# A change to a kernel

A Trainium2 kernel in Tile. Each change is traced through the code before it is run; then its result is given, and at the end why.

## The inputs

From the reference program:

~~~python
D_MODEL = 1024
BATCH = 1
SEQ = 256
DEPTH = 2
N_MIXERS = 2
N_RG_LAYERS = (DEPTH + 1) // 2
N_NSA_LAYERS = DEPTH // 2
RMS_EPS = 1e-6
D_FF = 4 * D_MODEL
D_RNN = D_MODEL
RG_BLOCKS = 4
RG_BLOCK_W = D_RNN // RG_BLOCKS
CONV_W = 4
RG_C = 8.0
N_HEADS = 16
HEAD_DIM = D_MODEL // N_HEADS
N_KV_GROUPS = 4
HEADS_PER_GROUP = N_HEADS // N_KV_GROUPS
CMP_LEN = 32
CMP_STRIDE = 16
CMP_RATIO = CMP_LEN // CMP_STRIDE
SLC_LEN = 64
N_SELECT = 16
WINDOW = 512
Q_BLOCK = 128
Q_COLS = N_HEADS * HEAD_DIM
KV_COLS = N_KV_GROUPS * HEAD_DIM
GATE_COLS = 3 * N_HEADS
NSA_IN_COLS = Q_COLS + 6 * KV_COLS + GATE_COLS
ALIBI_MAX = 8.0
NEG_INF = -1e30
FORCE_BONUS = 1e4
kernel_name = 'hybrid_rglru_nsa_trunk'
~~~

The reference program's inputs, by name, type and shape:

~~~text
x: float32 [1, 256, 1024]
norm_mix: float32 [2, 1024]
norm_ffn: float32 [2, 1024]
norm_final: float32 [1024]
rg_w_in: float32 [1, 1024, 2048]
rg_conv_w: float32 [1, 4, 1024]
rg_conv_b: float32 [1, 1024]
rg_w_a: float32 [1, 4, 256, 256]
rg_b_a: float32 [1, 1024]
rg_w_x: float32 [1, 4, 256, 256]
rg_b_x: float32 [1, 1024]
rg_lambda: float32 [1, 1024]
rg_w_out: float32 [1, 1024, 1024]
nsa_w_in: float32 [1, 1024, 2608]
nsa_b_gate: float32 [1, 48]
nsa_pe_k: float32 [1, 32, 64]
nsa_pe_v: float32 [1, 32, 64]
nsa_w1_k: float32 [1, 2048, 64]
nsa_w2_k: float32 [1, 64, 64]
nsa_w1_v: float32 [1, 2048, 64]
nsa_w2_v: float32 [1, 64, 64]
nsa_w_out: float32 [1, 1024, 1024]
mlp_w_up: float32 [2, 1024, 4096]
mlp_w_down: float32 [2, 4096, 1024]
~~~

## The kernel

This version passes the check below.

~~~python
from contextlib import ExitStack
import numpy as np
import concourse.bass as bass
import concourse.tile as tile
from concourse import mybir
from concourse._compat import with_exitstack
F32 = mybir.dt.float32
F32R = mybir.dt.float32r
AF = mybir.ActivationFunctionType
OP = mybir.AluOpType
AX = mybir.AxisListType
PSUM = bass.MemoryType.PSUM
P = 128
S = 256
D = 1024
KC = D // P
NF = 32
NH = 16
NEG = -1e30
EPS = 1e-6
NVCOL = 560
NB = 15
NCP = 16
V_GM, V_GF, V_GL = 0, 16, 32
V_CW, V_CB, V_BA, V_BX, V_LAM = 40, 72, 80, 88, 96
V_PEK, V_PEV, V_BG = 104, 120, 136
V_N = 184
C_ID, C_D0, C_D1, C_DC, C_MC, C_BM, C_QS, C_SL = 0, 128, 256, 512, 544, 576, 584, 592
C_N = 608
def weight_pieces():
    order = []
    for m in range(4):
        order.append(("in", 8 + m))
    order.append(("gate", 0))
    order += [("in", 12), ("in", 13), ("gate", 1), ("in", 14), ("in", 15), ("gate", 2),
              ("in", 0), ("in", 1), ("gate", 3)]
    order += [("in", m) for m in range(2, 8)]
    order += [("out", m) for m in range(8)]
    order += mlp_pieces(0)
    order += [("ck", 0), ("ck", 1), ("cv", 0), ("cv", 1), ("ks", 0), ("kw", 0), ("w1k", 0)]
    order += [("v", i) for i in range(4)]
    order += [("w1v", 0)]
    order += [("q", m) for m in range(4)]
    order += [("ks", 1), ("kw", 1)]
    order += [("q", m) for m in range(4, 8)]
    order += [("o0", m) for m in range(4)]
    order += [("o1", m) for m in range(4)]
    order += mlp_pieces(1)
    return order
def mlp_pieces(i):
    return [("up%d" % i, m) for m in range(NF)] + [("dn%d" % i, m * 4 + j) for m in range(8) for j in range(4)]
def piece_cols(name):
    return 2 * NVCOL if name == "v" else 1024
@with_exitstack
def trunk_kernel(ctx: ExitStack, tc: tile.TileContext, x_in, vec_in, const_in, w2_in, wts, out):
    nc = tc.nc
    ctx.enter_context(tc.manual_schedule())
    pe, dve, act, pool = nc.tensor, nc.vector, nc.scalar, nc.gpsimd
    consts = ctx.enter_context(tc.tile_pool(name="consts", bufs=1))
    xpool = ctx.enter_context(tc.tile_pool(name="xres", bufs=1))
    hpool = ctx.enter_context(tc.tile_pool(name="hsplit", bufs=1))
    raw = ctx.enter_context(tc.tile_pool(name="raw", bufs=5))
    wsp = ctx.enter_context(tc.tile_pool(name="wsplit", bufs=7))
    spool = ctx.enter_context(tc.tile_pool(name="stats", bufs=1))
    order = weight_pieces()
    offs = np.concatenate([[0], np.cumsum([P * piece_cols(n) for n, _ in order])]).tolist()
    state = {"dma": 0, "split": 0, "get": 0}
    raws, ready = {}, {}
    WMAX = 2 * NVCOL
    def issue():
        i = state["dma"]
        if i >= len(order):
            return
        n = piece_cols(order[i][0])
        t = raw.tile([P, WMAX], F32, name="raw", tag="raw")
        nc.sync.dma_start(t[:, :n], wts[offs[i]:offs[i + 1]].rearrange("(p n) -> p n", p=P))
        raws[i] = t
        state["dma"] += 1
    def split(lo_eng=None):
        i = state["split"]
        if i >= len(order):
            return
        while state["dma"] <= min(i + 4, len(order) - 1):
            issue()
        n = piece_cols(order[i][0])
        r = raws.pop(i)
        hi = wsp.tile([P, WMAX], F32R, name="whi", tag="whi")
        lo = wsp.tile([P, WMAX], F32R, name="wlo", tag="wlo")
        act.copy(hi[:, :n], r[:, :n])
        (lo_eng or dve).tensor_tensor(lo[:, :n], r[:, :n], hi[:, :n].bitcast(F32), op=OP.subtract)
        ready[i] = (hi, lo)
        state["split"] += 1
    def get(name, idx):
        i = state["get"]
        assert order[i] == (name, idx), (order[i], name, idx)
        state["get"] += 1
        return ready.pop(i)
    def mm3(ps, wh, wl, xh, xl, start, stop):
        pe.matmul(ps, wh, xh, start=start, stop=False)
        pe.matmul(ps, wh, xl, start=False, stop=False)
        pe.matmul(ps, wl, xh, start=False, stop=stop)
    vec = consts.tile([P, V_N], F32, name="vec")
    nc.scalar.dma_start(vec, vec_in)
    xt = xpool.tile([P, KC, S], F32, name="xt")
    nc.scalar.dma_start(xt, x_in)
    cst = consts.tile([P, C_N], F32, name="cst")
    nc.gpsimd.dma_start(cst, const_in)
    w2raw = consts.tile([64, 192], F32, name="w2raw")
    nc.gpsimd.dma_start(w2raw, w2_in)
    ones = consts.tile([P, P], F32, name="ones")
    pool.memset(ones, 1.0)
    epst = consts.tile([P, 1], F32, name="epst")
    pool.memset(epst, EPS)
    hh = hpool.tile([P, KC, S], F32R, name="hh")
    hl = hpool.tile([P, KC, S], F32R, name="hl")
    acc = spool.tile([P, S], F32, name="acc")
    rstd = spool.tile([P, S + 2], F32, name="rstd")
    def chunk_stats(m):
        if m == 0:
            pool.tensor_tensor(acc, xt[:, 0], xt[:, 0], op=OP.mult)
        else:
            sq = spool.tile([P, S], F32, name="sq", tag="sq", bufs=2)
            pool.tensor_tensor(sq, xt[:, m], xt[:, m], op=OP.mult)
            pool.tensor_tensor(acc, acc, sq, op=OP.add)
    def chunk_h(m, gcol):
        g = vec[:, gcol + m:gcol + m + 1]
        act.activation(hh[:, m], xt[:, m], AF.Identity, scale=g)
        dve.scalar_tensor_tensor(hl[:, m], xt[:, m], g, hh[:, m].bitcast(F32), op0=OP.mult, op1=OP.subtract)
    def stats_mm(ps, natural=False):
        pe.matmul(ps[:, :S], ones, acc, start=True, stop=True)
        if natural:
            for i in range(2):
                pe.matmul(ps[:, S + i:S + i + 1], acc[:, i * P:(i + 1) * P], ones[:, 0:1], start=True, stop=True)
    def stats_fin(ps, natural=False):
        n = S + 2 if natural else S
        act.activation(rstd[:, :n], ps[:, :n], AF.Sqrt, bias=epst, scale=1.0 / D)
        dve.reciprocal(rstd[:, :n], rstd[:, :n])
    rs = rstd[:, :S]
    def proj(z, name, idx, kk=None, after_first=None):
        wh, wl = get(name, idx)
        for k in range(KC):
            w = slice(k * P, (k + 1) * P)
            mm3(z, wh[:, w], wl[:, w], hh[:, k], hl[:, k], k == 0, k == KC - 1)
    def residual(z, m):
        dve.tensor_tensor(xt[:, m], xt[:, m], z, op=OP.add)
    for _ in range(4):
        issue()
    for k in range(KC):
        chunk_stats(k)
        chunk_h(k, V_GM)
        if k == 1:
            split()
    for _ in range(4):
        split()
    with ExitStack() as ph:
        rg = ph.enter_context(tc.tile_pool(name="rg", bufs=1))
        tmp = ph.enter_context(tc.tile_pool(name="rgtmp", bufs=2))
        zps = ph.enter_context(tc.tile_pool(name="rgz", bufs=6, space=PSUM))
        sps = ph.enter_context(tc.tile_pool(name="rgs", bufs=1, space=PSUM))
        lam = vec[:, V_LAM:V_LAM + 8]
        sp = rg.tile([P, 8], F32, name="sp")
        nsp = rg.tile([P, 8], F32, name="nsp")
        e8 = rg.tile([P, 8], F32, name="e8")
        s8 = rg.tile([P, 8], F32, name="s8")
        s2 = rg.tile([P, 8], F32, name="s2")
        ac = rg.tile([P, 8], F32, name="ac")
        dve.scalar_tensor_tensor(e8, lam, -1.0, lam, op0=OP.mult, op1=OP.max)
        act.activation(e8, e8, AF.Exp, scale=-1.0)
        dve.tensor_scalar(s8, e8, 2.0, None, op0=OP.add)
        dve.reciprocal(s8, s8)
        dve.tensor_tensor(s8, s8, e8, op=OP.mult)
        dve.tensor_tensor(s2, s8, s8, op=OP.mult)
        NT = 9
        dve.tensor_scalar(ac, s2, 1.0 / (2 * NT + 1), 1.0 / (2 * NT - 1), op0=OP.mult, op1=OP.add)
        for j in range(NT - 2, -1, -1):
            dve.tensor_tensor(ac, ac, s2, op=OP.mult)
            dve.tensor_scalar(ac, ac, 1.0 / (2 * j + 1), None, op0=OP.add)
        dve.tensor_tensor(ac, ac, s8, op=OP.mult)
        dve.tensor_scalar(sp, lam, -1.0, 0.0, op0=OP.mult, op1=OP.max)
        dve.scalar_tensor_tensor(sp, ac, 2.0, sp, op0=OP.mult, op1=OP.add)
        dve.tensor_scalar(nsp, sp, -8.0, None, op0=OP.mult)
        dve.tensor_scalar(sp, sp, 8.0, None, op0=OP.mult)
        st = sps.tile([P, 512], F32, name="st", tag="st")
        r_t, i_t, t_t, a_t, y_t = ({} for _ in range(5))
        xb, xbh, xbl = {}, {}, {}
        def rtile(d, key, name, bufs=8, dt=F32):
            d[key] = rg.tile([P, S], dt, name=name, tag=name, bufs=bufs)
            return d[key]
        def xb_chunk(m):
            z = zps.tile([P, S], F32, name="z", tag="z")
            proj(z, "in", 8 + m)
            if m == 0:
                stats_mm(st)
                stats_fin(st)
            split()
            xp = tmp.tile([P, S + 3], F32, name="xp", tag="xp")
            pool.memset(xp[:, :3], 0.0)
            dve.tensor_tensor(xp[:, 3:], z, rs, op=OP.mult)
            c = rtile(xb, m, "xb", bufs=4)
            cw = lambda i: vec[:, V_CW + i * 8 + m:V_CW + i * 8 + m + 1]
            act.activation(c, xp[:, 3:], AF.Identity, bias=vec[:, V_CB + m:V_CB + m + 1], scale=cw(3))
            for i in range(3):
                dve.scalar_tensor_tensor(c, xp[:, i:i + S], cw(i), c, op0=OP.mult, op1=OP.add)
            hi, lo = rtile(xbh, m, "xbh", dt=F32R), rtile(xbl, m, "xbl", dt=F32R)
            act.copy(hi, c)
            dve.tensor_tensor(lo, c, hi.bitcast(F32), op=OP.subtract)
        def gate_block(b):
            wh, wl = get("gate", b)
            for mo in range(2):
                m = 2 * b + mo
                for which in range(2):
                    z = zps.tile([P, S], F32, name="z", tag="z")
                    for k in range(2):
                        o = ((which * 2 + mo) * 2 + k) * P
                        mm3(z, wh[:, o:o + P], wl[:, o:o + P], xbh[2 * b + k], xbl[2 * b + k], k == 0, k == 1)
                    if which == 0:
                        act.activation(rtile(r_t, m, "r", bufs=8), z, AF.Sigmoid, bias=vec[:, V_BA + m:V_BA + m + 1])
                    else:
                        act.activation(rtile(i_t, m, "i"), z, AF.Sigmoid, bias=vec[:, V_BX + m:V_BX + m + 1])
                pool.tensor_tensor(i_t[m], i_t[m], xb[m], op=OP.mult)
                act.activation(rtile(t_t, m, "t"), r_t[m], AF.Tanh, scale=sp[:, m:m + 1])
            split()
        def lru_exp(ms):
            for m in ms:
                a_t[m] = r_t[m]
                act.activation(a_t[m], r_t[m], AF.Exp, scale=nsp[:, m:m + 1])
            for m in ms:
                a2 = tmp.tile([P, S], F32, name="a2", tag="a2")
                act.activation(a2, a_t[m], AF.Square)
                dve.scalar_tensor_tensor(t_t[m], a2, 1.0, t_t[m], op0=OP.add, op1=OP.mult)
        def lru_scan(ms):
            for m in ms:
                act.activation(t_t[m], t_t[m], AF.Sqrt)
            for m in ms:
                dve.tensor_tensor(i_t[m], i_t[m], t_t[m], op=OP.mult)
                dve.tensor_tensor_scan(t_t[m], a_t[m], i_t[m], 0.0, op0=OP.mult, op1=OP.add)
        def y_chunk(m):
            z = zps.tile([P, S], F32, name="z", tag="z")
            proj(z, "in", m)
            split()
            dve.tensor_tensor(rtile(y_t, m, "y"), z, rs, op=OP.mult)
        ph_, pl_ = {}, {}
        def y_gelu(ms):
            for m in ms:
                act.activation(y_t[m], y_t[m], AF.Gelu_apprx_tanh)
            for m in ms:
                pool.tensor_tensor(y_t[m], y_t[m], t_t[m], op=OP.mult)
                hi, lo = rtile(ph_, m, "xbh", dt=F32R), rtile(pl_, m, "xbl", dt=F32R)
                act.copy(hi, y_t[m])
                dve.tensor_tensor(lo, y_t[m], hi.bitcast(F32), op=OP.subtract)
        for m in range(4):
            xb_chunk(m)
        gate_block(0)
        xb_chunk(4)
        xb_chunk(5)
        gate_block(1)
        xb_chunk(6)
        xb_chunk(7)
        gate_block(2)
        y_chunk(0)
        y_chunk(1)
        gate_block(3)
        lru_exp(range(8))
        y_chunk(2)
        lru_scan(range(8))
        for m in range(3, 8):
            y_chunk(m)
            if m == 4:
                y_gelu(range(0, 4))
        y_gelu(range(4, 8))
        for m in range(8):
            z = zps.tile([P, S], F32, name="z", tag="z")
            wh, wl = get("out", m)
            for k in range(KC):
                w = slice(k * P, (k + 1) * P)
                mm3(z, wh[:, w], wl[:, w], ph_[k], pl_[k], k == 0, k == KC - 1)
            split()
            residual(z, m)
            chunk_h(m, V_GF)
            chunk_stats(m)
    def mlp(layer, epilogue):
        with ExitStack() as ph:
            up = ph.enter_context(tc.tile_pool(name="up%d" % layer, bufs=1))
            tmp = ph.enter_context(tc.tile_pool(name="mtmp%d" % layer, bufs=2))
            zps = ph.enter_context(tc.tile_pool(name="mz%d" % layer, bufs=6, space=PSUM))
            sps = ph.enter_context(tc.tile_pool(name="ms%d" % layer, bufs=1, space=PSUM))
            uh = [up.tile([P, S], F32R, name="uh", tag="uh", bufs=NF) for _ in range(NF)]
            ul = [up.tile([P, S], F32R, name="ul", tag="ul", bufs=NF) for _ in range(NF)]
            st = sps.tile([P, 512], F32, name="st", tag="st")
            for m in range(NF):
                z = zps.tile([P, S], F32, name="z", tag="z")
                proj(z, "up%d" % layer, m)
                if m == 0:
                    stats_mm(st)
                    stats_fin(st)
                split()
                t = tmp.tile([P, S], F32, name="t", tag="t")
                dve.scalar_tensor_tensor(t, z, 0.0, rs, op0=OP.max, op1=OP.mult)
                u = tmp.tile([P, S], F32, name="u", tag="u")
                act.activation(u, t, AF.Square)
                act.activation(uh[m], t, AF.Square)
                dve.tensor_tensor(ul[m], u, uh[m].bitcast(F32), op=OP.subtract)
            for m in range(8):
                z = zps.tile([P, S], F32, name="z", tag="z")
                for j in range(4):
                    wh, wl = get("dn%d" % layer, m * 4 + j)
                    for k in range(8):
                        w = slice(k * P, (k + 1) * P)
                        mm3(z, wh[:, w], wl[:, w], uh[j * 8 + k], ul[j * 8 + k],
                            j == 0 and k == 0, j == 3 and k == 7)
                    split()
                residual(z, m)
                epilogue(m)
    def to_mix(m):
        chunk_h(m, V_GM + 8)
        chunk_stats(m)
    mlp(0, to_mix)
    with ExitStack() as ph:
        at = ph.enter_context(tc.tile_pool(name="at", bufs=1))
        fps = ph.enter_context(tc.tile_pool(name="fz", bufs=2, space=PSUM))
        kh = at.tile([P, 4, 2 * S + NCP], F32R, name="kh")
        kl = at.tile([P, 4, 2 * S + NCP], F32R, name="kl")
        pool.memset(kl.bitcast(F32), 0.0)
        vh = at.tile([P, 2, 2, S], F32R, name="vh")
        vl = at.tile([P, 2, 2, S], F32R, name="vl")
        gts = at.tile([P, 2, NH, 3], F32, name="gts")
        bdh = [at.tile([P, 512], F32R, name="bdh%d" % p) for p in range(2)]
        bdl = [at.tile([P, 512], F32R, name="bdl%d" % p) for p in range(2)]
        identf = cst[:, C_ID:C_ID + P]
        idr = at.tile([P, P], F32R, name="idr")
        dmr = at.tile([P, P + S], F32R, name="dmr")
        act.copy(idr, identf)
        act.copy(dmr, cst[:, C_D0:C_D0 + P + S])
        sa = [None] * 8
        sb = [None] * 8
        def qchunk(c, z):
            t = at.tile([P, S], F32, name="qt", tag="t", bufs=2)
            dve.scalar_tensor_tensor(t, z, cst[:, C_QS + c:C_QS + c + 1], rs, op0=OP.mult, op1=OP.mult)
            a = sa[c] = at.tile([P, S], F32R, name="sa", tag="sa", bufs=6)
            b = sb[c] = at.tile([P, S], F32R, name="sb", tag="sb", bufs=6)
            act.copy(a[:64], t[:64])
            act.copy(b[64:], t[64:])
            dve.tensor_tensor(a[64:], t[:64], a[:64].bitcast(F32), op=OP.subtract)
            dve.tensor_tensor(b[:64], t[64:], b[64:].bitcast(F32), op=OP.subtract)
        def kchunk(gp, br, z):
            t = at.tile([P, S], F32, name="kt", tag="t", bufs=2)
            dve.tensor_tensor(t, z, rs, op=OP.mult)
            cs = slice(br * S, (br + 1) * S)
            for hf in range(2):
                own, oth = slice(hf * 64, hf * 64 + 64), slice(64 - hf * 64, 128 - hf * 64)
                g = gp * 2 + hf
                act.copy(kh[own, g, cs], t[own])
                act.copy(kh[oth, g, cs], t[own])
                dve.tensor_tensor(kl[own, g, cs], t[own], kh[own, g, cs].bitcast(F32), op=OP.subtract)
        with ExitStack() as pre:
            ct = pre.enter_context(tc.tile_pool(name="ct", bufs=1))
            pps = pre.enter_context(tc.tile_pool(name="pre_ps", bufs=1, space=PSUM))
            st = pps.tile([P, 512], F32, name="st", tag="m", bufs=2)
            ZW = 62
            def compress_z(zf, gp, z):
                for hf in range(2):
                    g = gp * 2 + hf
                    own = slice(hf * 64, hf * 64 + 64)
                    dst = zf[:, g * NB:(g + 1) * NB].rearrange("p n l -> p (n l)")
                    dve.tensor_tensor(dst[:64], z[own, :240], rs[own, :240], op=OP.mult)
                    dve.tensor_tensor(dst[64:], z[own, 16:], rs[own, 16:], op=OP.mult)
            def compress_split(which, zf):
                pecol = V_PEK if which == 0 else V_PEV
                pool.tensor_copy(zf[:, 60], vec[:, pecol:pecol + 16])
                pool.memset(zf[:, 61], 0.0)
                zh = ct.tile([P, ZW, 16], F32R, name="zh", tag="zh%d" % which)
                zl = ct.tile([P, ZW, 16], F32R, name="zl", tag="zl%d" % which)
                act.copy(zh, zf)
                dve.tensor_tensor(zl, zf, zh.bitcast(F32), op=OP.subtract)
                return zh, zl
            def compress_mm(which, zh, zl):
                wh, wl = get("w1k" if which == 0 else "w1v", 0)
                hp = pps.tile([64, 512], F32, name="hp", tag="m", bufs=2)
                for l in range(16):
                    w = slice(l * 64, (l + 1) * 64)
                    mm3(hp[:, :ZW], wh[:, w], wl[:, w], zh[:, :, l], zl[:, :, l], l == 0, l == 15)
                split()
                cb = ct.tile([64, 2], F32, name="cb", tag="cb%d" % which)
                dve.tensor_copy(cb, hp[:, 60:62])
                hid = ct.tile([64, 4, NCP], F32, name="hid", tag="hid%d" % which)
                pool.memset(hid, 0.0)
                act.activation(hid[:, :, :NB], hp[:, :60].rearrange("p (g n) -> p g n", g=4),
                               AF.Gelu_apprx_tanh, bias=cb[:, 0:1])
                return hid
            w2h = ct.tile([64, 192], F32R, name="w2h")
            w2l = ct.tile([64, 192], F32R, name="w2l")
            act.copy(w2h, w2raw)
            dve.tensor_tensor(w2l, w2raw, w2h.bitcast(F32), op=OP.subtract)
            def kc_out(hid):
                h_h = ct.tile([64, 4 * NCP], F32R, name="hkh")
                h_l = ct.tile([64, 4 * NCP], F32R, name="hkl")
                hf_ = hid.rearrange("p g n -> p (g n)")
                act.copy(h_h, hf_)
                dve.tensor_tensor(h_l, hf_, h_h.bitcast(F32), op=OP.subtract)
                o = pps.tile([P, 4 * NCP], F32, name="kco", tag="m", bufs=2)
                mm3(o, w2h[:, :P], w2l[:, :P], h_h, h_l, True, True)
                o4 = o.rearrange("p (g n) -> p g n", g=4)
                act.copy(kh[:, :, 2 * S:], o4)
                for hf in range(2):
                    own = slice(hf * 64, hf * 64 + 64)
                    dve.tensor_tensor(kl[own, hf::2, 2 * S:], o4[own, hf::2],
                                      kh[own, hf::2, 2 * S:].bitcast(F32), op=OP.subtract)
            def vc_out(hid):
                rep = ct.tile([64, 4, 4, NCP], F32R, name="hvh")
                repl = ct.tile([64, 4, 4, NCP], F32R, name="hvl")
                hb = hid[:, :, None, :].to_broadcast([64, 4, 4, NCP])
                for g in range(4):
                    hb = hid[:, g, None, :].to_broadcast([64, 4, NCP])
                    act.copy(rep[:, g], hb)
                    dve.tensor_tensor(repl[:, g], hb, rep[:, g].bitcast(F32), op=OP.subtract)
                for p in range(2):
                    lh = rep[:, 2 * p:2 * p + 2].rearrange("p g c n -> p (g c n)")
                    ll = repl[:, 2 * p:2 * p + 2].rearrange("p g c n -> p (g c n)")
                    o = pps.tile([P, 64], F32, name="vco", tag="m", bufs=2)
                    mm3(o, lh, ll, w2h[:, P:], w2l[:, P:], True, True)
                    bd = ct.tile([P, 8, 64], F32, name="bd", tag="bd")
                    dve.tensor_tensor(bd, o[:, None, :].to_broadcast([P, 8, 64]),
                                      cst[:, C_BM:C_BM + 8, None].to_broadcast([P, 8, 64]), op=OP.mult)
                    bf = bd.rearrange("p j e -> p (j e)")
                    act.copy(bdh[p], bf)
                    dve.tensor_tensor(bdl[p], bf, bdh[p].bitcast(F32), op=OP.subtract)
            zks = []
            for i, nm in enumerate(("ck", "cv")):
                zf = ct.tile([P, ZW, 16], F32, name="zf", tag="zf")
                for gp in range(2):
                    z = fps.tile([P, S], F32, name="z", tag="z")
                    proj(z, nm, gp)
                    if i == 0 and gp == 0:
                        stats_mm(st, True)
                        stats_fin(st, True)
                    split()
                    compress_z(zf, gp, z)
                zks.append(compress_split(i, zf))
            zk, zv = zks
            for br, nm in enumerate(("ks", "kw")):
                z = fps.tile([P, S], F32, name="z", tag="z")
                proj(z, nm, 0)
                split()
                kchunk(0, br, z)
            hid_k = compress_mm(0, *zk)
            vz = [[pps.tile([P, 512], F32, name="vz", tag="vz%d%d" % (h, b)) for b in range(2)] for h in range(2)]
            for i in range(4):
                wh, wl = get("v", i)
                for kk in range(2):
                    k = 2 * i + kk
                    for h in range(2):
                        ts_ = slice(h * P, (h + 1) * P)
                        for b, (c0, n) in enumerate(((0, S + 48), (S + 48, S))):
                            ws = slice(kk * NVCOL + c0, kk * NVCOL + c0 + n)
                            ps = vz[h][b][:, :n]
                            pe.matmul(ps, hh[:, k, ts_], wh[:, ws], start=(k == 0), stop=False)
                            pe.matmul(ps, hh[:, k, ts_], wl[:, ws], start=False, stop=False)
                            pe.matmul(ps, hl[:, k, ts_], wh[:, ws], start=False, stop=(k == KC - 1))
                split()
                if i == 0:
                    kc_out(hid_k)
            for h in range(2):
                rc = rstd[:, S + h:S + h + 1]
                dve.scalar_tensor_tensor(gts[:, h].rearrange("p a b -> p (a b)"), vz[h][0][:, S:S + 48], rc,
                                         vec[:, V_BG:V_BG + 48], op0=OP.mult, op1=OP.add)
                for b in range(2):
                    act.activation(vh[:, h, b], vz[h][b][:, :S], AF.Identity, scale=rc)
                    dve.scalar_tensor_tensor(vl[:, h, b], vz[h][b][:, :S], rc, vh[:, h, b].bitcast(F32),
                                             op0=OP.mult, op1=OP.subtract)
            gflat = gts.rearrange("p h a b -> p (h a b)")
            hid_v = compress_mm(1, *zv)
            act.activation(gflat, gflat, AF.Sigmoid)
            for c in range(4):
                z = fps.tile([P, S], F32, name="z", tag="z")
                proj(z, "q", c)
                if c == 0:
                    vc_out(hid_v)
                split()
                qchunk(c, z)
        at2 = ph.enter_context(tc.tile_pool(name="at2", bufs=1))
        s0p = ph.enter_context(tc.tile_pool(name="s0p", bufs=1, space=PSUM))
        s1p = ph.enter_context(tc.tile_pool(name="s1p", bufs=1, space=PSUM))
        app = ph.enter_context(tc.tile_pool(name="app", bufs=1, space=PSUM))
        oh = [at2.tile([P, S], F32R, name="oh", tag="oh", bufs=8) for _ in range(8)]
        ol = [at2.tile([P, S], F32R, name="ol", tag="ol", bufs=8) for _ in range(8)]
        pch, pcl = [None, None], [None, None]
        heads = [(p, c, hf) for p in range(2) for c in range(4) for hf in range(2)]
        pt_, pth_, ptl_ = {}, {}, {}
        def cmp_softmax(p):
            sc = app.tile([P, 8, 2, NCP], F32, name="sc", tag="ct")
            for c in range(4):
                for hf in range(2):
                    x = (sb if hf else sa)[4 * p + c]
                    g = 2 * p + hf
                    for qc in range(2):
                        o = sc[:, hf * 4 + c, qc]
                        qs = slice(qc * P, (qc + 1) * P)
                        pe.matmul(o, x[:, qs], kh[:, g, 2 * S:], start=True, stop=False)
                        pe.matmul(o, x[:, qs], kl[:, g, 2 * S:], start=False, stop=True)
            s = at2.tile([P, 8, 2, NCP], F32, name="cs", tag="cs", bufs=1)
            dc = cst[:, None, C_DC:C_DC + 32].to_broadcast([P, 8, 32])
            mc = cst[:, None, C_MC:C_MC + 32].to_broadcast([P, 8, 32])
            sl = cst[:, C_SL + 8 * p:C_SL + 8 * p + 8, None].to_broadcast([P, 8, 32])
            f3 = lambda t: t.rearrange("p j q n -> p j (q n)")
            f2 = lambda t: t.rearrange("p j q n -> p (j q) n")
            dve.tensor_tensor(f3(s), f3(sc), dc, op=OP.add)
            mx = at2.tile([P, 16], F32, name="cmx", tag="cmx", bufs=1)
            dve.tensor_reduce(mx, f2(s), axis=AX.X, op=OP.max)
            dve.tensor_tensor(f2(s), f2(s), mx[:, :, None].to_broadcast([P, 16, NCP]), op=OP.subtract)
            dve.tensor_tensor(f3(s), f3(s), sl, op=OP.mult)
            act.activation(f3(s), f3(s), AF.Exp)
            dve.tensor_tensor(f3(s), f3(s), mc, op=OP.mult)
            dve.tensor_reduce(mx, f2(s), axis=AX.X, op=OP.add)
            dve.tensor_scalar(mx, mx, 1e-30, None, op0=OP.max)
            dve.reciprocal(mx, mx)
            for g in range(2):
                h0 = (2 * p + g) * 4
                dve.tensor_tensor(mx[:, g * 8:(g + 1) * 8].rearrange("p (c q) -> p c q", c=4),
                                  mx[:, g * 8:(g + 1) * 8].rearrange("p (c q) -> p c q", c=4),
                                  gts[:, :, h0:h0 + 4, 0].rearrange("p q c -> p c q"), op=OP.mult)
            sq_ = at2.tile([P, 2, 8, NCP], F32, name="cs2", tag="cs2", bufs=1)
            for qc in range(2):
                dve.tensor_tensor(sq_[:, qc], s[:, :, qc],
                                  mx.rearrange("p (j q) -> p j q", q=2)[:, :, qc, None].to_broadcast([P, 8, NCP]),
                                  op=OP.mult)
            return sq_
        def cmp_transpose(p, sq_):
            ct_ = app.tile([P, S], F32, name="ctp", tag="ct")
            for qc in range(2):
                pe.transpose(ct_[:, qc * P:(qc + 1) * P], sq_[:, qc].rearrange("p j n -> p (j n)"), identf)
            pch[p] = at2.tile([P, S], F32R, name="pch", tag="pch", bufs=1)
            pcl[p] = at2.tile([P, S], F32R, name="pcl", tag="pcl", bufs=1)
            act.copy(pch[p], ct_)
            dve.tensor_tensor(pcl[p], ct_, pch[p].bitcast(F32), op=OP.subtract)
        def scores(s):
            p, c, hf = heads[s]
            g = 2 * p + hf
            h = g * 4 + c
            slope = float(2.0 ** (-8.0 * (h + 1) / 16))
            x = (sb if hf else sa)[4 * p + c]
            mx = at2.tile([P, 8], F32, name="mx", tag="mx", bufs=2)
            sm = at2.tile([P, 8], F32, name="sm", tag="sm", bufs=2)
            pt = at2.tile([P, 6 * P], F32, name="pt", tag="pt", bufs=2)
            pt_[s] = (pt, sm, h)
            for qc in range(2):
                nk = (qc + 1) * P
                sp_ = (s1p if qc else s0p).tile([P, 2, nk], F32, name="s%d" % qc, tag="s")
                qs = slice(qc * P, (qc + 1) * P)
                krow = lambda t, r: t[r, g, :2 * S].rearrange("p (b k) -> p b k", b=2)[:, :, :nk]
                dm = dmr[:, qc * P:qc * P + nk]
                pe.matmul(sp_, x[:, qs], krow(kh, slice(0, P)), start=True, stop=False)
                pe.matmul(sp_, x[:, qs], krow(kl, slice(0, P)), start=False, stop=False)
                pe.matmul(sp_, idr, dm[:, None, :].to_broadcast([P, 2, nk]), start=False, stop=True)
                mq = mx[:, 2 * qc:2 * qc + 2]
                dve.tensor_reduce(mq, sp_, axis=AX.X, op=OP.max)
                dve.tensor_scalar(mq, mq, -slope, None, op0=OP.mult)
                for b in range(2):
                    o = (qc * 2 * P) + b * nk
                    act.activation(pt[:, o:o + nk], sp_[:, b], AF.Exp, bias=mx[:, 2 * qc + b:2 * qc + b + 1],
                                   scale=slope, accum_out=sm[:, 2 * qc + b:2 * qc + b + 1])
        def rescale(s):
            pt, sm, h = pt_[s]
            dve.tensor_scalar(sm[:, :4], sm[:, :4], 1e-30, None, op0=OP.max)
            dve.reciprocal(sm[:, :4], sm[:, :4])
            s2_ = sm[:, :4].rearrange("p (q b) -> p q b", q=2)
            dve.tensor_tensor(s2_, s2_, gts[:, :, h, 1:3], op=OP.mult)
            for qc in range(2):
                nk = (qc + 1) * P
                v = pt[:, qc * 2 * P:qc * 2 * P + 2 * nk].rearrange("p (b k) -> p b k", b=2)
                pool.tensor_tensor(v, v, sm[:, 2 * qc:2 * qc + 2, None].to_broadcast([P, 2, nk]), op=OP.mult)
        def transposes(s):
            pt, _, _ = pt_.pop(s)
            pth_[s], ptl_[s] = [], []
            for b in range(2):
                tp = app.tile([P, 3 * P], F32, name="tp", tag="tp%d" % b)
                for i, o in enumerate((b * P, 2 * P + b * S, 2 * P + b * S + P)):
                    pe.transpose(tp[:, i * P:(i + 1) * P], pt[:, o:o + P], identf)
                hi = at2.tile([P, 3 * P], F32R, name="pth", tag="pth", bufs=4)
                lo = at2.tile([P, 3 * P], F32R, name="ptl", tag="ptl", bufs=4)
                act.copy(hi, tp)
                dve.tensor_tensor(lo, tp, hi.bitcast(F32), op=OP.subtract)
                pth_[s].append(hi)
                ptl_[s].append(lo)
        def pv(s):
            p, c, hf = heads[s]
            g = 2 * p + hf
            j = hf * 4 + c
            cc = 4 * p + c
            o = app.tile([64, S], F32, name="o", tag="o")
            b64 = slice(j * 64, (j + 1) * 64)
            mm3(o, bdh[p][:, b64], bdl[p][:, b64], pch[p], pcl[p], True, False)
            gs = slice(g * 64, (g + 1) * 64)
            for b in range(2):
                hi, lo = pth_[s][b], ptl_[s][b]
                mm3(o, vh[:, 0, b, gs], vl[:, 0, b, gs], hi[:, :S], lo[:, :S], False, False)
                mm3(o[:, P:], vh[:, 1, b, gs], vl[:, 1, b, gs], hi[:, S:], lo[:, S:], False, b == 1)
            own = slice(hf * 64, hf * 64 + 64)
            act.copy(oh[cc][own], o)
            dve.tensor_tensor(ol[cc][own], o, oh[cc][own].bitcast(F32), op=OP.subtract)
        fillers = []
        def add_proj(name, idx, done):
            box = {}
            def part(i):
                def run():
                    if i == 0:
                        box["w"] = get(name, idx)
                        box["z"] = fps.tile([P, S], F32, name="z", tag="z")
                    wh, wl = box["w"]
                    for k in (2 * i, 2 * i + 1):
                        w = slice(k * P, (k + 1) * P)
                        mm3(box["z"], wh[:, w], wl[:, w], hh[:, k], hl[:, k], k == 0, k == KC - 1)
                    if i == 3:
                        split()
                        done(box["z"])
                return run
            fillers.extend(part(i) for i in range(4))
        for br, nm in enumerate(("ks", "kw")):
            add_proj(nm, 1, lambda z, br=br: kchunk(1, br, z))
        for c in range(4, 8):
            add_proj("q", c, lambda z, c=c: qchunk(c, z))
        obox = {}
        def out_part(half, m, done):
            def part(i):
                def run():
                    key = (half, m // 2)
                    if key not in obox:
                        obox[key] = get("o%d" % half, m // 2)
                    if i == 0:
                        obox["z"] = fps.tile([P, S], F32, name="z", tag="z")
                    wh, wl = obox[key]
                    for kk in (2 * i, 2 * i + 1):
                        o = (m % 2) * 512 + kk * P
                        k = half * 4 + kk
                        mm3(obox["z"], wh[:, o:o + P], wl[:, o:o + P], oh[k], ol[k], kk == 0, kk == 3)
                    if i == 1:
                        if m % 2:
                            split()
                        done(obox["z"])
                return run
            return [part(0), part(1)]
        late = []
        for m in range(8):
            late += out_part(0, m, lambda z, m=m: residual(z, m))
        def fill(n):
            for _ in range(n):
                if fillers:
                    fillers.pop(0)()
        sqs = {}
        sqs[0] = cmp_softmax(0)
        quota = {**{s: 3 for s in range(8)}, **{s: 2 for s in range(10, 18)}}
        for s in range(19):
            if s < 16:
                scores(s)
            nf = quota.get(s, 0)
            if s == 10:
                fillers += late
            fill((nf + 1) // 2)
            if s == 0:
                cmp_transpose(0, sqs[0])
            if s == 8:
                sqs[1] = cmp_softmax(1)
            if 1 <= s <= 16:
                transposes(s - 1)
            fill(nf // 2)
            if s == 9:
                cmp_transpose(1, sqs[1])
            if 2 <= s <= 17:
                pv(s - 2)
            if s < 16:
                rescale(s)
        fill(99)
        for m in range(8):
            for f in out_part(1, m, lambda z, m=m: residual(z, m)):
                f()
            chunk_h(m, V_GF + 8)
            chunk_stats(m)
    fin = ctx.enter_context(tc.tile_pool(name="fin", bufs=1))
    xg = fin.tile([P, KC, S], F32, name="xg")
    def to_final(m):
        chunk_stats(m)
        act.activation(xg[:, m], xt[:, m], AF.Identity, scale=vec[:, V_GL + m:V_GL + m + 1])
    mlp(1, to_final)
    fp = ctx.enter_context(tc.tile_pool(name="finps", bufs=1, space=PSUM))
    st = fp.tile([P, 512], F32, name="st")
    stats_mm(st)
    stats_fin(st)
    for m in range(KC):
        (pool if m in (2, 5) else dve).tensor_tensor(xg[:, m], xg[:, m], rs, op=OP.mult)
        (nc.sync if m % 2 else nc.scalar).dma_start(out[:, m], xg[:, m])
def _chunk(w, m):
    return w[:, m * P:(m + 1) * P].reshape(-1, P, P).transpose(1, 0, 2).reshape(P, -1)
def _arrange(inp):
    f = {k: np.asarray(v) for k, v in inp.items()}
    x = f["x"][0]
    xT = np.ascontiguousarray(x.reshape(S, KC, P).transpose(2, 1, 0))
    cols = lambda v: v.reshape(-1, P).T
    dup = lambda a: np.concatenate([a, a], axis=0)
    pe2 = lambda a: np.concatenate([a[:16].T, a[16:].T], axis=0)
    vec = np.concatenate([
        cols(f["norm_mix"][0]), cols(f["norm_mix"][1]), cols(f["norm_ffn"][0]), cols(f["norm_ffn"][1]),
        cols(f["norm_final"]),
        *[cols(f["rg_conv_w"][0, i]) for i in range(4)],
        cols(f["rg_conv_b"][0]), cols(f["rg_b_a"][0]), cols(f["rg_b_x"][0]), cols(f["rg_lambda"][0]),
        pe2(f["nsa_pe_k"][0]), pe2(f["nsa_pe_v"][0]),
        np.broadcast_to(f["nsa_b_gate"][0], (P, 48)),
    ], axis=1)
    w2 = np.concatenate([f["nsa_w2_k"][0], f["nsa_w2_k"][0], f["nsa_w2_v"][0]], axis=1)
    win = f["nsa_w_in"][0]
    perm = []
    for p in range(2):
        for c in range(4):
            for hf in range(2):
                h = (2 * p + hf) * 4 + c
                perm += list(range(h * 64, (h + 1) * 64))
    wq = win[:, perm]
    kv = lambda i: win[:, D + i * S:D + (i + 1) * S]
    wv = np.concatenate([kv(3), win[:, D + 6 * S:], kv(5)], axis=1).reshape(KC, P, NVCOL)
    wo = f["nsa_w_out"][0][perm]
    w1 = {"w1k": f["nsa_w1_k"][0], "w1v": f["nsa_w1_v"][0]}
    def piece(name, i):
        if name == "in":
            return _chunk(f["rg_w_in"][0], i)
        if name == "gate":
            ws = [f["rg_w_a"][0, i], f["rg_w_x"][0, i]]
            return np.concatenate([_chunk(w, m) for w in ws for m in range(2)], axis=1)
        if name == "out":
            return _chunk(f["rg_w_out"][0], i)
        if name[:2] == "up":
            return _chunk(f["mlp_w_up"][int(name[2])], i)
        if name[:2] == "dn":
            w = f["mlp_w_down"][int(name[2])]
            return _chunk(w[(i % 4) * D:(i % 4 + 1) * D], i // 4)
        if name in ("ck", "cv", "ks", "kw"):
            return _chunk(kv({"ck": 0, "cv": 1, "ks": 2, "kw": 4}[name]), i)
        if name == "v":
            return wv[2 * i:2 * i + 2].transpose(1, 0, 2).reshape(P, -1)
        if name in w1:
            w = w1[name].reshape(2, 16, 64, 64)
            return w.transpose(0, 2, 1, 3).reshape(P, -1)
        if name == "q":
            return _chunk(wq, i)
        half = int(name[1])
        w = wo[half * 512:(half + 1) * 512]
        return np.concatenate([_chunk(w, 2 * i), _chunk(w, 2 * i + 1)], axis=1)
    wts = np.concatenate([np.ascontiguousarray(piece(n, i)).reshape(-1) for n, i in weight_pieces()])
    h = np.arange(1, NH + 1, dtype=np.float64)
    slope = 2.0 ** (-8.0 * h / NH)
    q = np.arange(P)[:, None]
    k = np.arange(S)[None, :]
    d0 = np.where(k[:, :P] <= q, -(q - k[:, :P]), NEG)
    d1 = np.where(k <= q + P, -(q + P - k), NEG)
    n = np.arange(NCP)[None, :]
    dc, mc = [], []
    for qc in range(2):
        d = q + qc * P - (16 * n + 31)
        ok = (d >= 0) & (n < NB)
        dc.append(np.where(ok, -d, NEG))
        mc.append(np.where(ok, 1.0, 0.0))
    bm = np.where(np.arange(P)[:, None] // NCP == np.arange(8)[None, :], 1.0, 0.0)
    qs = np.zeros((P, 8))
    sl = np.zeros((P, 16))
    for p in range(2):
        for c in range(4):
            for hf in range(2):
                hd = (2 * p + hf) * 4 + c
                qs[hf * 64:(hf + 1) * 64, 4 * p + c] = 0.125 / slope[hd]
                sl[:, 8 * p + hf * 4 + c] = slope[hd]
    cst = np.concatenate([np.eye(P), d0, d1, *dc, *mc, bm, qs, sl], axis=1).astype(np.float32)
    return [xT, np.ascontiguousarray(vec), cst, np.ascontiguousarray(w2), wts]
def kernel(**inputs):
    import concourse.bacc as _bacc
    from concourse.bass_utils import run_bass_kernel_spmd as _run
    nc = _bacc.Bacc("TRN2", target_bir_lowering=False, num_devices=1)
    arrays, args = {}, []
    for i, a in enumerate(_arrange(inputs)):
        arrays["in_%d_dram" % i] = a
        args.append(nc.dram_tensor("in_%d_dram" % i, a.shape, mybir.dt.from_np(a.dtype), kind="ExternalInput").ap())
    args.append(nc.dram_tensor("out_0_dram", (P, KC, S), F32, kind="ExternalOutput").ap())
    with tile.TileContext(nc) as tc:
        trunk_kernel(tc, *args)
    r = _run(nc, [arrays], core_ids=[0])
    got = r.results[0]["out_0_dram"]
    return np.ascontiguousarray(got.transpose(2, 1, 0).reshape(1, S, D))
~~~

## The check

Each version is built for the chip and then run in the instruction-level simulator with its race detector on. The run must end, and the outputs must be finite and agree with the reference within bounds. A version can fail by a data race, a semaphore race, a deadlock, NaN or inf, wrong values, a read of memory that it has not written, or a refusal by the build. The simulator fills memory that was never written with NaN and refuses most reads of bytes that still belong to an earlier tile. Tile gives a tile its slot at its first write; tiles of one tag take their slots in the order in which the code first writes them, while other ready work may be reordered; a deadlock over slots is found when the kernel is built.

## Change 1, to the kernel above

~~~diff
--- before.py
+++ after.py
@@ -29,12 +29,10 @@
 C_N = 608
 def weight_pieces():
     order = []
-    for m in range(4):
-        order.append(("in", 8 + m))
-    order.append(("gate", 0))
-    order += [("in", 12), ("in", 13), ("gate", 1), ("in", 14), ("in", 15), ("gate", 2),
-              ("in", 0), ("in", 1), ("gate", 3)]
-    order += [("in", m) for m in range(2, 8)]
+    order += [("in", 8 + m) for m in range(5)]
+    order += [("gate", 0), ("in", 13), ("in", 14), ("gate", 1), ("in", 15), ("in", 0), ("gate", 2),
+              ("in", 1), ("in", 2), ("gate", 3)]
+    order += [("in", m) for m in range(3, 8)]
     order += [("out", m) for m in range(8)]
     order += mlp_pieces(0)
     order += [("ck", 0), ("ck", 1), ("cv", 0), ("cv", 1), ("ks", 0), ("kw", 0), ("w1k", 0)]
@@ -64,7 +62,7 @@
     spool = ctx.enter_context(tc.tile_pool(name="stats", bufs=1))
     order = weight_pieces()
     offs = np.concatenate([[0], np.cumsum([P * piece_cols(n) for n, _ in order])]).tolist()
-    state = {"dma": 0, "split": 0, "get": 0}
+    state = {"dma": 0, "split": 0, "lo": 0, "get": 0}
     raws, ready = {}, {}
     WMAX = 2 * NVCOL
     def issue():
@@ -76,24 +74,42 @@
         nc.sync.dma_start(t[:, :n], wts[offs[i]:offs[i + 1]].rearrange("(p n) -> p n", p=P))
         raws[i] = t
         state["dma"] += 1
-    def split(lo_eng=None):
+    def split_hi():
         i = state["split"]
         if i >= len(order):
             return
         while state["dma"] <= min(i + 4, len(order) - 1):
             issue()
         n = piece_cols(order[i][0])
-        r = raws.pop(i)
         hi = wsp.tile([P, WMAX], F32R, name="whi", tag="whi")
         lo = wsp.tile([P, WMAX], F32R, name="wlo", tag="wlo")
-        act.copy(hi[:, :n], r[:, :n])
-        (lo_eng or dve).tensor_tensor(lo[:, :n], r[:, :n], hi[:, :n].bitcast(F32), op=OP.subtract)
+        act.copy(hi[:, :n], raws[i][:, :n])
         ready[i] = (hi, lo)
         state["split"] += 1
+    def split_lo(eng=None):
+        i = state["lo"]
+        if i >= state["split"]:
+            return
+        n = piece_cols(order[i][0])
+        hi, lo = ready[i]
+        (eng or dve).tensor_tensor(lo[:, :n], raws.pop(i)[:, :n], hi[:, :n].bitcast(F32), op=OP.subtract)
+        state["lo"] += 1
+    deferred = []
+    def later(fn):
+        deferred.append(fn)
+    def flush():
+        todo, deferred[:] = deferred[:], []
+        for fn in todo:
+            fn()
+    def tick(eng=None):
+        split_lo(eng)
+        flush()
+        split_hi()
     def get(name, idx):
         i = state["get"]
         assert order[i] == (name, idx), (order[i], name, idx)
         state["get"] += 1
+        assert state["lo"] > i
         return ready.pop(i)
     def mm3(ps, wh, wl, xh, xl, start, stop):
         pe.matmul(ps, wh, xh, start=start, stop=False)
@@ -145,13 +161,16 @@
         dve.tensor_tensor(xt[:, m], xt[:, m], z, op=OP.add)
     for _ in range(4):
         issue()
+    split_hi()
     for k in range(KC):
         chunk_stats(k)
         chunk_h(k, V_GM)
         if k == 1:
-            split()
+            split_lo()
+    split_hi()
     for _ in range(4):
-        split()
+        split_hi()
+        split_lo()
     with ExitStack() as ph:
         rg = ph.enter_context(tc.tile_pool(name="rg", bufs=1))
         tmp = ph.enter_context(tc.tile_pool(name="rgtmp", bufs=2))
@@ -192,18 +211,20 @@
             if m == 0:
                 stats_mm(st)
                 stats_fin(st)
-            split()
+            tick(pool if m % 2 else None)
             xp = tmp.tile([P, S + 3], F32, name="xp", tag="xp")
             pool.memset(xp[:, :3], 0.0)
             dve.tensor_tensor(xp[:, 3:], z, rs, op=OP.mult)
-            c = rtile(xb, m, "xb", bufs=4)
+            c = rtile(xb, m, "xb", bufs=6)
             cw = lambda i: vec[:, V_CW + i * 8 + m:V_CW + i * 8 + m + 1]
             act.activation(c, xp[:, 3:], AF.Identity, bias=vec[:, V_CB + m:V_CB + m + 1], scale=cw(3))
-            for i in range(3):
-                dve.scalar_tensor_tensor(c, xp[:, i:i + S], cw(i), c, op0=OP.mult, op1=OP.add)
-            hi, lo = rtile(xbh, m, "xbh", dt=F32R), rtile(xbl, m, "xbl", dt=F32R)
-            act.copy(hi, c)
-            dve.tensor_tensor(lo, c, hi.bitcast(F32), op=OP.subtract)
+            def conv():
+                for i in range(3):
+                    dve.scalar_tensor_tensor(c, xp[:, i:i + S], cw(i), c, op0=OP.mult, op1=OP.add)
+                hi, lo = rtile(xbh, m, "xbh", dt=F32R), rtile(xbl, m, "xbl", dt=F32R)
+                dve.tensor_copy(hi, c)
+                dve.tensor_tensor(lo, c, hi.bitcast(F32), op=OP.subtract)
+            later(conv)
         def gate_block(b):
             wh, wl = get("gate", b)
             for mo in range(2):
@@ -219,62 +240,63 @@
                         act.activation(rtile(i_t, m, "i"), z, AF.Sigmoid, bias=vec[:, V_BX + m:V_BX + m + 1])
                 pool.tensor_tensor(i_t[m], i_t[m], xb[m], op=OP.mult)
                 act.activation(rtile(t_t, m, "t"), r_t[m], AF.Tanh, scale=sp[:, m:m + 1])
-            split()
+            tick(pool)
         def lru_exp(ms):
             for m in ms:
                 a_t[m] = r_t[m]
                 act.activation(a_t[m], r_t[m], AF.Exp, scale=nsp[:, m:m + 1])
-            for m in ms:
                 a2 = tmp.tile([P, S], F32, name="a2", tag="a2")
-                act.activation(a2, a_t[m], AF.Square)
+                pool.tensor_tensor(a2, a_t[m], a_t[m], op=OP.mult)
                 dve.scalar_tensor_tensor(t_t[m], a2, 1.0, t_t[m], op0=OP.add, op1=OP.mult)
         def lru_scan(ms):
             for m in ms:
                 act.activation(t_t[m], t_t[m], AF.Sqrt)
-            for m in ms:
                 dve.tensor_tensor(i_t[m], i_t[m], t_t[m], op=OP.mult)
                 dve.tensor_tensor_scan(t_t[m], a_t[m], i_t[m], 0.0, op0=OP.mult, op1=OP.add)
-        def y_chunk(m):
+        def y_chunk(m, eng=None):
             z = zps.tile([P, S], F32, name="z", tag="z")
             proj(z, "in", m)
-            split()
+            tick(eng)
             dve.tensor_tensor(rtile(y_t, m, "y"), z, rs, op=OP.mult)
         ph_, pl_ = {}, {}
         def y_gelu(ms):
             for m in ms:
                 act.activation(y_t[m], y_t[m], AF.Gelu_apprx_tanh)
-            for m in ms:
-                pool.tensor_tensor(y_t[m], y_t[m], t_t[m], op=OP.mult)
+                dve.tensor_tensor(y_t[m], y_t[m], t_t[m], op=OP.mult)
                 hi, lo = rtile(ph_, m, "xbh", dt=F32R), rtile(pl_, m, "xbl", dt=F32R)
-                act.copy(hi, y_t[m])
+                dve.tensor_copy(hi, y_t[m])
                 dve.tensor_tensor(lo, y_t[m], hi.bitcast(F32), op=OP.subtract)
-        for m in range(4):
+        for m in range(5):
             xb_chunk(m)
         gate_block(0)
-        xb_chunk(4)
         xb_chunk(5)
+        xb_chunk(6)
         gate_block(1)
-        xb_chunk(6)
+        lru_exp(range(0, 4))
         xb_chunk(7)
+        lru_scan(range(0, 4))
+        y_chunk(0)
         gate_block(2)
-        y_chunk(0)
         y_chunk(1)
+        y_chunk(2, pool)
         gate_block(3)
-        lru_exp(range(8))
-        y_chunk(2)
-        lru_scan(range(8))
-        for m in range(3, 8):
-            y_chunk(m)
-            if m == 4:
-                y_gelu(range(0, 4))
-        y_gelu(range(4, 8))
+        lru_exp(range(4, 8))
+        y_chunk(3)
+        lru_scan(range(4, 8))
+        y_chunk(4, pool)
+        y_gelu(range(0, 4))
+        y_chunk(5)
+        y_chunk(6)
+        y_gelu(range(4, 6))
+        y_chunk(7)
+        y_gelu(range(6, 8))
         for m in range(8):
             z = zps.tile([P, S], F32, name="z", tag="z")
             wh, wl = get("out", m)
             for k in range(KC):
                 w = slice(k * P, (k + 1) * P)
                 mm3(z, wh[:, w], wl[:, w], ph_[k], pl_[k], k == 0, k == KC - 1)
-            split()
+            tick()
             residual(z, m)
             chunk_h(m, V_GF)
             chunk_stats(m)
@@ -293,13 +315,13 @@
                 if m == 0:
                     stats_mm(st)
                     stats_fin(st)
-                split()
+                tick()
                 t = tmp.tile([P, S], F32, name="t", tag="t")
                 dve.scalar_tensor_tensor(t, z, 0.0, rs, op0=OP.max, op1=OP.mult)
                 u = tmp.tile([P, S], F32, name="u", tag="u")
                 act.activation(u, t, AF.Square)
                 act.activation(uh[m], t, AF.Square)
-                dve.tensor_tensor(ul[m], u, uh[m].bitcast(F32), op=OP.subtract)
+                later(lambda u=u, m=m: dve.tensor_tensor(ul[m], u, uh[m].bitcast(F32), op=OP.subtract))
             for m in range(8):
                 z = zps.tile([P, S], F32, name="z", tag="z")
                 for j in range(4):
@@ -308,7 +330,7 @@
                         w = slice(k * P, (k + 1) * P)
                         mm3(z, wh[:, w], wl[:, w], uh[j * 8 + k], ul[j * 8 + k],
                             j == 0 and k == 0, j == 3 and k == 7)
-                    split()
+                    tick()
                 residual(z, m)
                 epilogue(m)
     def to_mix(m):
@@ -379,7 +401,7 @@
                 for l in range(16):
                     w = slice(l * 64, (l + 1) * 64)
                     mm3(hp[:, :ZW], wh[:, w], wl[:, w], zh[:, :, l], zl[:, :, l], l == 0, l == 15)
-                split()
+                tick()
                 cb = ct.tile([64, 2], F32, name="cb", tag="cb%d" % which)
                 dve.tensor_copy(cb, hp[:, 60:62])
                 hid = ct.tile([64, 4, NCP], F32, name="hid", tag="hid%d" % which)
@@ -433,14 +455,14 @@
                     if i == 0 and gp == 0:
                         stats_mm(st, True)
                         stats_fin(st, True)
-                    split()
+                    tick()
                     compress_z(zf, gp, z)
                 zks.append(compress_split(i, zf))
             zk, zv = zks
             for br, nm in enumerate(("ks", "kw")):
                 z = fps.tile([P, S], F32, name="z", tag="z")
                 proj(z, nm, 0)
-                split()
+                tick()
                 kchunk(0, br, z)
             hid_k = compress_mm(0, *zk)
             vz = [[pps.tile([P, 512], F32, name="vz", tag="vz%d%d" % (h, b)) for b in range(2)] for h in range(2)]
@@ -456,7 +478,7 @@
                             pe.matmul(ps, hh[:, k, ts_], wh[:, ws], start=(k == 0), stop=False)
                             pe.matmul(ps, hh[:, k, ts_], wl[:, ws], start=False, stop=False)
                             pe.matmul(ps, hl[:, k, ts_], wh[:, ws], start=False, stop=(k == KC - 1))
-                split()
+                tick()
                 if i == 0:
                     kc_out(hid_k)
             for h in range(2):
@@ -475,7 +497,7 @@
                 proj(z, "q", c)
                 if c == 0:
                     vc_out(hid_v)
-                split()
+                tick()
                 qchunk(c, z)
         at2 = ph.enter_context(tc.tile_pool(name="at2", bufs=1))
         s0p = ph.enter_context(tc.tile_pool(name="s0p", bufs=1, space=PSUM))
@@ -610,7 +632,7 @@
                         w = slice(k * P, (k + 1) * P)
                         mm3(box["z"], wh[:, w], wl[:, w], hh[:, k], hl[:, k], k == 0, k == KC - 1)
                     if i == 3:
-                        split()
+                        tick()
                         done(box["z"])
                 return run
             fillers.extend(part(i) for i in range(4))
@@ -634,7 +656,7 @@
                         mm3(obox["z"], wh[:, o:o + P], wl[:, o:o + P], oh[k], ol[k], kk == 0, kk == 3)
                     if i == 1:
                         if m % 2:
-                            split()
+                            tick()
                         done(obox["z"])
                 return run
             return [part(0), part(1)]
~~~

### Trace

1. The diff, hunk by hunk.
 - `weight_pieces`: the first-layer order becomes in8–12, gate0, in13, in14, gate1, in15, in0, gate2, in1, in2, gate3, in3–7.
 - `split` becomes `split_hi` (tags `raw`, `whi`) and `split_lo` (tag `wlo`, counter `state["lo"]`). `later`, `flush` and `tick` are new, and `get` gains an assert.
 - Prelude: the first high half comes before the chunk loop, and the halves are staggered.
 - `xb_chunk`: tag `xb` goes from 4 to 6 buffers. The convolution and the `xbh`/`xbl` writes are deferred, and the high half is made by `dve.tensor_copy`.
 - `gate_block` ticks with `pool`. `lru_exp`, `lru_scan` and `y_gelu` merge their loops, and some operations change engine.
 - The first-layer call sequence is reordered.
 - `mlp`: the write of `ul[m]` is deferred. Every other `split()` becomes a `tick`: with `pool` for odd m in `xb_chunk`, with `eng` in `y_chunk`, plain elsewhere.

2. Does the piece order match the calls? The calls run `xb_chunk` 0–4 (in8–12), gate 0, xb 5 and 6 (in13, in14), gate 1, xb 7 (in15), y 0 (in0), gate 2, y 1 and 2, gate 3, y 3 to 7. That is the new list item by item. `_arrange` packs `wts` from the same `weight_pieces()`, so offsets and contents follow. Closed.

3. Counters by hand.
 - `split_hi` takes piece 0 and `split_lo` takes 0 at k == 1. Then `split_hi` takes 1, and four rounds give hi2 lo1, hi3 lo2, hi4 lo3, hi5 lo4. At the end `split` = 6 and `lo` = 5.
 - Tick n does lo(5+n), then hi(6+n). `get` of piece n sees `lo` = 5+n, so `assert state["lo"] > i` holds.
 - One tick follows each piece: gates, `v`, `w1k`, `w1v`, the fillers at `i == 3`, and the `o` pieces at odd m.
 - Near the end `split_hi` returns at `len(order)`. `split_lo` finishes the last low half one tick later and then returns on `i >= state["split"]`. The last pieces are fetched well after that, since `lo` leads by 5.

4. Slots of `whi` and `wlo`, 7 each. Before the first chunk there are six high tiles. At tick 0, hi(6) fills the seventh. At tick 1, hi(7) needs the slot of piece 0, whose matmuls were all written in `xb_chunk(0)`. At a middle tick n, pieces n to n+6 hold seven slots and piece n−1 has had its last reader. `wlo` is first written by `split_lo`, one piece behind, so it needs no more. Closed.

5. Slots of `raw`, 5.
 - hi(0) issues through raw 4. hi(1) issues raw 5, after lo(0) has been written, so raw 0's slot serves it.
 - hi(2) runs `while state["dma"] <= min(i + 4, ...)` and issues raw 6 while raws 1 to 5 are held. That is six tiles for five slots, and lo(1), the last reader of raw 1, stands after this DMA in the code.
 - Is there a cycle? Raw 6 waits for lo(1) on the Vector queue. lo(1) needs hi(1) on the Scalar queue and raw 1, both earlier.
 - The weight DMAs stand alone on `nc.sync` until the output stores, so the stalled DMA blocks only later weights. hi(2) reads raw 2, already issued, and none of hi(2) to hi(5) or lo(1) to lo(4) reads raw 6 or later: hi(5) reads raw 5.
 - raw 7 waits for lo(2), raw 8 for lo(3) and raw 9 for lo(4), in the same order as the queue.
 - Ready work may pass a write that waits for a slot, so the graph has no cycle. Only a builder that places every engine in one strict code order would stall here, and no printed line shows what `manual_schedule` does beyond that rule.
 - In steady state lo(i) precedes hi(i+1), which issues raw i+5, so raws i+1 to i+5 make exactly five.

6. Is a deferred convolution flushed before its reader?
 - conv 0 runs in the tick of xb 1, and so on to conv 3 in the tick of xb 4. Gate 0 reads `xbh` 0 and 1: written.
 - Gate 0's tick runs conv 4 and xb 6's tick runs conv 5. Gate 1 reads 2 and 3: written. Gate 1's tick runs conv 6, and y 0's tick runs conv 7.
 - Gate 2 reads 4 and 5, gate 3 reads 6 and 7: all written.
 - Each gate also multiplies by `xb[m]` with m = 2b, 2b+1, whose convolution is finished by then.
 - `conv` closes over `c`, `xp`, `cw` and `m` of its own call, so no late binding arises.

7. Do the deferred reads outlive their slots?
 - `xp` has two buffers, and conv(m) is flushed before `xp` of chunk m+1 is allocated.
 - `xb` holds 0–4 (five), gate 0 frees 0 and 1, then 2–6 (five), then 4–7. Six buffers suffice.
 - `xbh` has eight. `y_gelu(range(0, 4))` reuses the slots of 0–3 after gates 0 and 1, and the later calls come after gates 2 and 3. Nothing waits on a later reader.

8. The recurrence after its move. `lru_exp(range(0, 4))` follows gate 1, so `r_t`, `i_t` and `t_t` 0–3 exist, and the Tanh that reads `r_t[m]` precedes the in-place Exp. `a2` is `a_t` squared on GpSimd, all in SBUF, then (a2+1)·t on Vector. `lru_scan` keeps Sqrt, multiply, scan for each m. `y_gelu` 0–3 follows y 4, and 4–5 follow y 6 and the second scan. Each tile meets the same arithmetic as before.

9. Operands on new engines. `split_lo(pool)` subtracts SBUF tiles into SBUF. The Trainium skill's PSUM page bars GpSimd from PSUM only, and no operand there is PSUM. `dve.tensor_copy(hi, c)` writes an F32R tile. The Vector engine already writes F32R tiles here (`hl`, `wlo`), and `lo` is formed from whatever `hi` holds, so hi + lo still reproduces `c`. The Trainium skill does not say how Vector rounds to F32R. If it did not round, the low half would be zero and precision would rest on the matmul.

10. The MLP. `later(lambda u=u, m=m: ...)` binds its values. `u` has two buffers and u(m) is read in tick m+1, before u(m+1) is first written. `ul[30]` is written in the tick of m = 31. `ul[31]` is written in the first down-projection tick, after the j = 0 matmuls that read `ul` 0–7. Its first reader is j = 3, k = 7. Same-engine and cross-engine waits come from Tile.

11. Deferral does not touch PSUM: `z` is consumed by the multiply into `xp` or `t` right after the tick, and six banks remain as before. Space in SBUF grows by 2 KiB in `rg`. That phase holds about 115 KiB of long-lived pools and near 60 KiB of its own, under the 208 KiB the skill's SBUF page gives. Nothing is left in `deferred` when `rg` or `mlp` closes.

12. Weighing. Piece order, counters, first writes and slot lifetimes agree. The riskiest new access is raw 6's DMA, traced ahead of lo(1). It closes because lo(1) needs only hi(1) and raw 1. A build-time slot deadlock there is the remaining doubt, with F32R rounding on Vector a smaller one. The forecast is a pass.

Verdict before the run: it passes the check (chance of passing: 79 in 100).

### Result

The version passed the check.

## Why change 1 passed

A near version deadlocked:

~~~text
DeadlockException: Deadlock detected!
Tile raw_480 (needed by I-481, InstDMACopy from kernel.py::74) is waiting for a slot of tag 'raw' (without tag= or offset=, a tile's tag is its name) of pool 'raw' (bufs=5); all of that tag's slots are held by raw_248, raw_291, raw_334, raw_377, raw_420.
Tile xb_428 (needed by I-429, InstActivation from kernel.py::220) is waiting for a slot of tag 'xb' (without tag= or offset=, a tile's tag is its name) of pool 'rg' (bufs=4); all of that tag's slots are held by xb_256, xb_299, xb_342, xb_385.
[cut]
~~~

From that version to this one:

~~~diff
--- before.py
+++ after.py
@@ -216,5 +216,5 @@
             pool.memset(xp[:, :3], 0.0)
             dve.tensor_tensor(xp[:, 3:], z, rs, op=OP.mult)
-            c = rtile(xb, m, "xb", bufs=4)
+            c = rtile(xb, m, "xb", bufs=6)
             cw = lambda i: vec[:, V_CW + i * 8 + m:V_CW + i * 8 + m + 1]
             act.activation(c, xp[:, 3:], AF.Identity, bias=vec[:, V_CB + m:V_CB + m + 1], scale=cw(3))
~~~

The version holds because five `xb` tiles are live at once and `bufs=6` gives them slots. Five `xb_chunk` calls now precede `gate_block(0)`, and the last reader of `xb[0]` is `pool.tensor_tensor(i_t[m], i_t[m], xb[m], op=OP.mult)` in that gate. The code's lifetime count is: 0–4, then 2–6, then 4–7, peak five.

The near version differs only in `bufs=4`. Its message names xb_428, the fifth tile, needed by I-429, an InstActivation, with xb_256, xb_299, xb_342 and xb_385 holding all four slots. That activation writes `c` of chunk 4. Releasing xb_256 needs gate 0's multiply, which needs Sigmoids written later on the Scalar engine; likely they stay behind I-429.

raw_480 likely follows from this. It is the sixth raw tile counted from raw_248 and is issued in gate 0's tick. raw_248 is piece 10, whose `split_lo` runs on GpSimd in that same tick, written after the blocked multiply.

The rule, from the message and the code: a first write waits for a slot, so under `manual_schedule` the release that it waits for may not depend on work queued behind that write. The original kernel called four chunks before the gate, so four slots sufficed. The deadlock arises in the build; nothing reaches a chip.

The trace in hindsight. Step 7 decided it: "`xb` holds 0–4 (five), gate 0 frees 0 and 1, then 2–6 (five), then 4–7" recounts correctly, and its "Six buffers suffice" is the real protection. Step 12 named raw 6 as riskiest, while the near version's deadlock names xb_428 as well as a later raw tile.

Step 5 rested on a guess about the builder, "Ready work may pass a write that waits for a slot"; the near version suggests that ready Sigmoids on the same engine did not pass I-429 (likely). Raw 6 itself is safe on either reading within an engine, since its wait blocks only `nc.sync`. The pass settles the raw 6 doubt and, in the simulator, the F32R rounding on Vector; the chip's rounding was not run.

To carry over. When a change calls more producers before the consumer that releases their tiles, count the live tiles of each tag at that point, and check whether the releasing work, or any work that it needs, is queued behind the first write that waits, on that write's engine.
